# A change to a kernel

A Trainium2 kernel in Tile. Each change is traced through the code before it is run; then its result is given, and at the end why.

## The inputs

From the reference program:

~~~python
D_MODEL = 2048
BATCH = 1
SEQ = 512
DEPTH = 1
CHUNK = 64
PLE_DIM = 256
DN_HEADS = 16
DN_HEAD_DIM = 128
DN_WIDTH = DN_HEADS * DN_HEAD_DIM
SHORT_CONV = 4
CONV_CH = D_MODEL
CONV_KERNEL = 31
N_BRANCHES = 2
EPS = 1e-6
IN_SIZES = (3 * DN_WIDTH,
            DN_WIDTH,
            DN_HEADS,
            DN_HEADS,
            2 * CONV_CH,
            CONV_CH,
            N_BRANCHES * D_MODEL)
IN_COLS = sum(IN_SIZES)
kernel_name = "hybrid_gdn_conformer_streaming_block"
_drawn_inputs = setup_inputs
def setup_inputs(seed: int = 0) -> dict:
    key = jax.random.key(seed)
    ks = jax.random.split(key, 24)
    f32 = jnp.float32
    nrm = lambda k, shape, s: jax.random.normal(k, shape, f32) * s
    gain = lambda k, shape: 1.0 + 0.05 * jax.random.normal(k, shape, f32)
    dt = jnp.exp(jax.random.uniform(ks[7], (DEPTH, DN_HEADS), f32, np.log(1e-3), np.log(1e-1)))
    return {
        "x": nrm(ks[0], (BATCH, SEQ, D_MODEL), 1.0),
        "p": nrm(ks[1], (DEPTH, BATCH, SEQ, PLE_DIM), 1.0),
        "g_pre": gain(ks[2], (DEPTH, D_MODEL)),
        "w_in": nrm(ks[3], (DEPTH, D_MODEL, IN_COLS), D_MODEL ** -0.5),
        "b_gate": nrm(ks[4], (DEPTH, N_BRANCHES * D_MODEL), 0.02),
        "w_conv_qkv": nrm(ks[5], (DEPTH, SHORT_CONV, 3 * DN_WIDTH), SHORT_CONV ** -0.5),
        "a_log": jnp.log(jax.random.uniform(ks[6], (DEPTH, DN_HEADS), f32, 1.0, 16.0)),
        "dt_bias": dt + jnp.log(-jnp.expm1(-dt)),
        "g_dn_out": gain(ks[8], (DEPTH, DN_HEAD_DIM)),
        "w_dw": nrm(ks[9], (DEPTH, CONV_KERNEL, CONV_CH), CONV_KERNEL ** -0.5),
        "b_dw": nrm(ks[10], (DEPTH, CONV_CH), 0.02),
        "ln_g": gain(ks[11], (DEPTH, CONV_CH)),
        "ln_b": nrm(ks[12], (DEPTH, CONV_CH), 0.02),
        "w_br_a": nrm(ks[13], (DEPTH, DN_WIDTH, D_MODEL), DN_WIDTH ** -0.5),
        "w_br_b": nrm(ks[14], (DEPTH, CONV_CH, D_MODEL), CONV_CH ** -0.5),
        "w_out": nrm(ks[15], (DEPTH, D_MODEL, D_MODEL), D_MODEL ** -0.5),
        "g_post": gain(ks[16], (DEPTH, D_MODEL)),
        "w_ple_gate": nrm(ks[17], (DEPTH, D_MODEL, D_MODEL), D_MODEL ** -0.5),
        "w_ple_proj": nrm(ks[18], (DEPTH, PLE_DIM, D_MODEL), PLE_DIM ** -0.5),
        "g_ple": gain(ks[19], (DEPTH, D_MODEL)),
    }
def setup_inputs(seed=0):
    import zlib
    import numpy as np
    out = dict(_drawn_inputs(seed))
    spreads = {}
    factors = {'b_gate': 8.0, 'b_dw': 4.292, 'ln_g': 3.024, 'ln_b': 8.0}
    for name, (base, spread) in spreads.items():
        noise = np.random.default_rng([zlib.crc32(name.encode()), seed]).standard_normal(out[name].shape)
        drawn = base * np.exp(spread * noise) if base else spread * noise
        out[name] = __import__('jax').numpy.asarray(drawn.astype(out[name].dtype))
    for name, factor in factors.items():
        out[name] = (out[name] * factor).astype(out[name].dtype)
    return out
~~~

## The kernel

This version passes the check below. Parts that the changes do not touch are left out, as marked.

~~~python
from collections import deque
from contextlib import ExitStack
import numpy as np
import concourse.bass as bass
import concourse.tile as tile
from concourse import mybir
F32 = mybir.dt.float32
F32R = mybir.dt.float32r
AF = mybir.ActivationFunctionType
ALU = mybir.AluOpType
AX = mybir.AxisListType.X
P = 128
T = 512
NTT = T // P
D = 2048
NK = D // P
NH = 16
CHUNK = 64
EPS = 1e-6
PLE = 256
# ... lines 21 to 38 stand in the diff
V_ALOG = V_GDN + 1
V_DT = V_ALOG + NH
V_COLS = V_DT + NH
C_ID = 0
C_SWAP = 128
C_CUM = 256
# ... lines 45 to 70 left out
def _body(ctx, tc, A, out):
    nc = tc.nc
    PSUM = bass.MemoryType.PSUM
    mm = nc.tensor.matmul
    const = ctx.enter_context(tc.tile_pool(name="const", bufs=1, side="right"))
    rawp = ctx.enter_context(tc.tile_pool(name="rawp", bufs=3, side="right"))
    ring = ctx.enter_context(tc.tile_pool(name="ring", bufs=4))
    hpool = ctx.enter_context(tc.tile_pool(name="hpool", bufs=32))
    slots = ctx.enter_context(tc.tile_pool(name="slots", bufs=21, side="right"))
    small = ctx.enter_context(tc.tile_pool(name="small", bufs=2, side="right"))
    dram = ctx.enter_context(tc.tile_pool(name="dram", bufs=1, space=bass.MemoryType.DRAM))
# ... lines 82 to 84 left out
    ident = cst[:, C_ID:C_ID + P]
    half_c = const.tile([P, 8], F32, name="half_c")
    nc.gpsimd.memset(half_c, 0.5)
    mhalf_c = const.tile([P, 8], F32, name="mhalf_c")
    nc.gpsimd.memset(mhalf_c, -0.5)
    pin = tc.keep_in_program_order
    def cc(col, n=P):
        return cst[:, col:col + n]
    def vv(col, n=1):
# ... lines 94 to 99 stand in the diff
        src = prep_src.popleft()
        raw = rawp.tile([P, 1024], F32, tag="raw", name="raw", bufs=3)
        nc.sync.dma_start(raw, src)
        for q in range(2):
            rq = raw[:, q * T:(q + 1) * T]
# ... lines 105 to 111 stand in the diff
    def next_piece():
        while len(prepped) < 3 and prep_src:
            prep()
        return prepped.popleft()
    jobs = deque()
    active = []
    def spawn(gen, period, key=None):
        active.append([gen, period, period, key])
    def tick():
        for a in list(active):
            a[2] -= 1
            if a[2] <= 0:
                steps = next(a[0], "end")
                if steps == "end":
                    active.remove(a)
                else:
                    a[2] = steps or a[1]
    def finish(key=None):
        while any(key is None or a[3] == key for a in active):
            for a in list(active):
                if (key is None or a[3] == key) and next(a[0], "end") == "end":
                    active.remove(a)
    def run_jobs():
        while jobs:
            jobs.popleft()()
    gps = ctx.enter_context(tc.tile_pool(name="gps", bufs=2, space=PSUM, side="right"))
    def w_in_tile(t):
        return A["w_in"][t]
# ... lines 140 to 159 left out
    hT = []
# ... lines 161 to 173 left out
        ps = [xps.tile([P, T], F32, tag="xp", name="e_ps") for _ in range(NTT)]
# ... lines 175 to 182 left out
        for tt in range(NTT):
# ... lines 184 to 187 left out
    def load_x():
        with tc.tile_pool(name="xin", bufs=1) as xin, tc.tile_pool(name="xps", bufs=6, space=PSUM) as xps:
# ... lines 190 to 219 left out
            for k in range(NK):
                ps = xps.tile([P, T], F32, tag="xp", name="xp")
                for tt in range(NTT):
                    nc.tensor.transpose(ps[:, tt * P:(tt + 1) * P], xs[tt][:, k * P:(k + 1) * P], ident)
                hh = hpool.tile([P, T], F32R, tag="h", name="hh")
                hl = hpool.tile([P, T], F32R, tag="h", name="hl")
                nc.scalar.activation(hh, ps, AF.Copy, scale=vv(V_GPRE + k))
# ... lines 227 to 247 stand in the diff
    OPND = {"P1": "A11", "Q5": "S1", "P7": "S3", "P6": "S2", "P3": "S4", "P2": "A12", "Q4": "A22"}
    def stepper(gen, n=1):
        def f(k=None):
            for _ in range(n):
                next(gen, None)
        return f
    def z_phase():
        ctx_z = ExitStack()
        zs = ctx_z.enter_context(tc.tile_pool(name="zs", bufs=32))
        zps = ctx_z.enter_context(tc.tile_pool(name="zps", bufs=6, space=PSUM))
        S = {n: [None] * 4 for n in ("S1", "S2", "S3", "S4")}
        def tt_(dst, a, b, op):
            nc.vector.tensor_tensor(dst, a, b, op)
        def split_s(name, k2, src):
            hi = zs.tile([P, T], F32R, tag="S", name="zoh", bufs=32)
            nc.scalar.copy(hi, src)
            lo = zs.tile([P, T], F32R, tag="S", name="zol", bufs=32)
            tt_(lo, src, hi.bitcast(F32), ALU.subtract)
            S[name][k2] = (hi, lo)
        def form():
            for k2 in range(4):
# ... lines 269 to 273 left out
                s1 = slots.tile([P, T], F32, tag="s", name="zsf")
                s3_ = slots.tile([P, T], F32, tag="s", name="zsf")
# ... lines 276 to 288 left out
                for kk, c in both:
                    tt_(s1[:, c], s1[:, c], hf[kk + 8][:, LO], ALU.add)
                split_s("S4", k2, s1)
                yield
        def opnd(name, kk, t):
            if name in S:
                c = (kk % 2) * 256 + t * P
# ... lines 296 to 342 stand in the diff
                while len(sources) < 4 and entries:
                    enter()
                src = sources.popleft()
                cnt["piece"] += 1
                if cnt["piece"] % 3:
                    w = ring.tile([P, 1024], F32R, tag="w", name="w")
                    hi, lo = w[:, 0:T], w[:, T:]
                else:
                    hi, lo = [slots.tile([P, T], F32R, tag="s", name="zw") for _ in range(2)]
# ... lines 352 to 355 left out
        def run(products, side=None):
            ps = {pr: [zps.tile([P, T], F32, tag="z", name="zp") for _ in range(2)] for pr in products}
            for q in range(4):
                for pr in products:
                    for n in range(2):
                        wh, wl = piece()
                        for t in range(2):
                            lh, ll = opnd(OPND[pr], 2 * q + n, t)
                            mm(ps[pr][t], lh, wh, start=q + n == 0, stop=False)
                            mm(ps[pr][t], ll, wh, start=False, stop=False)
                            mm(ps[pr][t], lh, wl, start=False, stop=q == 3 and n == 1)
                    if side:
                        side()
# ... lines 369 to 394 stand in the diff
            for t in range(2):
                tt_(u2[t], ps["P6"][t], s1[t], ALU.add)
                tt_(d[t], s5[t], u2[t], ALU.subtract)
# ... lines 398 to 412 stand in the diff
    z_phase()
    def ba_job():
        ps = gps.tile([P, T], F32, tag="g", name="g")
        for qt in range(4):
            hi, lo = next_piece()
            both = hi_lo[id(hi)]
# ... lines 419 to 432 left out
    heads_ctx = ExitStack()
    hd = heads_ctx.enter_context(tc.tile_pool(name="hd", bufs=2))
    wps = heads_ctx.enter_context(tc.tile_pool(name="wps", bufs=2, space=PSUM))
    sps = heads_ctx.enter_context(tc.tile_pool(name="sps", bufs=4, space=PSUM))
    hp1 = heads_ctx.enter_context(tc.tile_pool(name="hp1", bufs=1))
# ... lines 438 to 460 left out
        for tt in range(NTT):
# ... lines 462 to 530 left out
        blk = hp1.tile([P, P], F32R, name="blk")
# ... lines 532 to 550 left out
            ed = hd.tile([P, 2, NTT, 64], F32, tag="W", name="E_mk", bufs=1)
# ... lines 552 to 561 left out
    o_a = [None] * NH
# ... lines 563 to 565 left out
        nc.scalar.activation(y, ps, AF.Copy, scale=vv(w0 + 3))
# ... lines 567 to 570 left out
    def evac_k(h):
        def f(ps):
            y = conv4(ps, 16 + h)
            kc = hd.tile([P, T], F32, tag="kc", name="kc", bufs=2)
            nc.scalar.activation(kc, y, AF.Silu)
            kq = hd.tile([P, NTT, 4, 64], F32, tag="kq", name="kq", bufs=4)
            nc.gpsimd.tensor_copy(kq[:, :, 0::3, :], kc.rearrange("p (t x i) -> p t x i", x=2, i=64))
            hstate[h].update(kc=kc, kq=kq)
        return f
    def evac_q(h):
        def f(ps):
            y = conv4(ps, h)
            nc.scalar.activation(hstate[h]["kq"][:, :, 1:3, :], y.rearrange("p (t x i) -> p t x i", x=2, i=64), AF.Silu)
        return f
    def evac_v(h):
        def f(ps):
            y = conv4(ps, 32 + h)
            vc = hd.tile([P, T], F32, tag="vc", name="vc", bufs=2)
            nc.scalar.activation(vc, y, AF.Silu)
            hstate[h].update(vc=vc)
        return f
    def head_scan(g, hh, G):
# ... lines 593 to 599 left out
        S = None
        for c in range(8):
# ... lines 602 to 617 left out
            if c < 7:
# ... lines 619 to 627 left out
                S = S2
# ... lines 629 to 635 left out
        for tt in range(NTT):
# ... lines 637 to 644 left out
        for tt in range(NTT):
# ... lines 646 to 649 left out
        for tt in range(NTT):
            nc.tensor.transpose(po[:, tt].rearrange("p x i -> p (x i)"), O[:, tt, :], ident)
        yield
        oa = slots.tile([P, T], F32, tag="s", name="oa")
# ... lines 654 to 656 left out
        o_a[h] = oa
    def group(g):
# ... lines 659 to 662 left out
        sq = hd.tile([P, 8], F32, tag="sq", name="sq")
        nk = hd.tile([P, 8], F32, tag="nk", name="nk")
        c_all = hd.tile([P, 8], F32, tag="c_all", name="c_all")
        W = hd.tile([P, 8, 2, 64], F32, tag="W", name="W", bufs=1)
        Ec = E.rearrange("p h t i -> p (h t) i")
        junk = hd.tile([P, P], F32, tag="junk", name="junk", bufs=1)
        heads = []
# ... lines 670 to 672 left out
        for hh, h, s4, kq, kc, vc in heads:
# ... lines 674 to 688 left out
        for hh, h, s4, kq, kc, vc in heads:
# ... lines 690 to 696 left out
        for hh, h, s4, kq, kc, vc in heads:
# ... lines 698 to 706 left out
        for hh, h, s4, kq, kc, vc in heads:
# ... lines 708 to 715 left out
        for hh, h, s4, kq, kc, vc in heads:
# ... lines 717 to 764 left out
        py = wps.tile([P, 8, 32], F32, tag="w", name="py")
# ... lines 766 to 791 left out
        while scans:
            wait = None
            for s in list(scans):
                got = next(s, "end")
                if got == "end":
                    scans.remove(s)
# ... lines 798 to 819 stand in the diff
            nc.scalar.activation(sg, ps, AF.Sigmoid)
            sg_t[i] = sg
        return f
    def dwconv(i, u):
        w0 = V_DW + i * TAPS
        y = cpool[0].tile([P, T], F32, tag=cpool[1], name="uc")
        nc.scalar.activation(y, u, AF.Identity, scale=vv(w0 + TAPS - 1), bias=vv(V_BDW + i))
        yield
        for s in range(1, TAPS):
            nc.vector.scalar_tensor_tensor(y[:, s:], u[:, 0:T - s], vv(w0 + TAPS - 1 - s), y[:, s:], ALU.mult, ALU.add)
            yield
        if i == 0:
            acc.append(slots.tile([P, T], F32, tag="s", name="acc"))
            nc.gpsimd.tensor_copy(acc[0], y)
        else:
# ... lines 835 to 877 stand in the diff
    def presum():
        for jp in range(2):
            for q in range(4):
                cs = [slice(n * T, n * T + T) for n in range(2)]
                a = [slots.tile([P, T], F32, tag="s", name="wsum") for n in range(2)]
# ... lines 883 to 895 left out
                yield from give(a, T1)
                yield from give(b, T3)
                yield from take(a, B22, True)
                yield 24
                yield from give(a, T2)
# ... lines 901 to 969 stand in the diff
            nc.scalar.activation(u, u, AF.Silu, scale=vv(V_LNG + i), bias=vv(V_LNB + i))
            yield
            if i + 3 < NK:
                load_zb(i + 3)
            nc.vector.tensor_tensor(u, u, zb[i], ALU.mult)
            uh = low(0, "uh")
            nc.scalar.copy(uh, u)
            ul = low(LOP if i < 33 - LOP else 0, "ul")
            nc.vector.tensor_tensor(ul, u, uh.bitcast(F32), ALU.subtract)
# ... lines 979 to 999 stand in the diff
    def sw_split(pool, tag, src):
        hi = pool.tile([P, T], F32R, tag=tag, name="oph")
        nc.scalar.copy(hi, src)
# ... lines 1003 to 1065 stand in the diff
    s3 = ctx.enter_context(tc.tile_pool(name="s3", bufs=20))
    fps = ctx.enter_context(tc.tile_pool(name="fps", bufs=6, space=PSUM))
    fsm = ctx.enter_context(tc.tile_pool(name="fsm", bufs=1))
    LOW, HIGH, ALL = (0, 1), (2, 3), (0, 1, 2, 3)
    SLOT, HP_, S3_ = (slots, "s"), (hpool, "h"), (s3, "s3")
    def unit(home, name, dt=F32):
        return home[0].tile([P, T], dt, tag=home[1], name=name)
    def bcast_row(src, j, home=S3_):
# ... lines 1074 to 1084 left out
    WHICH = {"P1": (WO, B11), "P2": (WO, B21), "P3": (WO, B22),
             "Q5": (sums, T1), "P6": (sums, T2), "P7": (sums, T3), "Q4": (sums, T4)}
    entries = deque()
# ... lines 1088 to 1091 left out
    def load(jp, pr, q):
        n = loads[0]
        loads[0] += 1
        if n < 3 or n % 8 in (1, 4, 7):
            raw = rawp.tile([P, 1024], F32, tag="raw", name="raw", bufs=3)
        else:
            raw = s3.tile([P, 1024], F32, tag="rw", name="rw", bufs=5)
        src, blk = WHICH[pr]
        nc.sync.dma_start(raw, src[jp, blk, q])
        sources.append(raw)
    def split_piece():
        src = sources.popleft()
        n = count[0]
        count[0] += 1
        two = []
# ... lines 1107 to 1114 left out
        hi, lo = two
# ... lines 1116 to 1127 left out
        wh, wl = piece
# ... lines 1129 to 1140 left out
        return gps.tile([P, T], F32, tag="g", name="f")
    def run(products, side=None):
        ps = {}
        for q in range(4):
            for pr in products:
                piece = next_piece_sw()
                if q == 0:
                    ps[pr] = [bank() for _ in range(2)]
                for t in range(2):
                    mms(ps[pr][t], pr, piece, q, t)
                if side:
                    side()
        return ps
    def snap(home, ps):
        t = unit(home, "snap")
        nc.scalar.copy(t, ps)
        return t
    def add(dst, a, b):
        nc.vector.tensor_tensor(dst, a, b, ALU.add)
        return dst
    def minus(dst, a, b):
        nc.vector.tensor_tensor(dst, a, b, ALU.subtract)
        return dst
# ... lines 1164 to 1170 left out
        def f(tt, n, c):
            j = 2 * jp + n
            junk = unit(S3_, "fjunk")
            nc.scalar.activation(junk, c, AF.Square, accum_out=ssm[:, tt, j:j + 1])
            nc.vector.tensor_tensor(c, c, gp[n], ALU.mult)
            x1[tt][j] = c
# ... lines 1177 to 1193 left out
    def post(tts, xr):
        rm = inv_rms(ssm[:, tts[0]:tts[0] + 2, :], f"m{tts[0]}")
        for j in range(4):
# ... lines 1197 to 1199 left out
            for k2 in (2 * j, 2 * j + 1):
# ... lines 1201 to 1204 left out
                xh = unit(HP_, "xh", F32R)
                nc.scalar.copy(xh, ps)
                xl = unit(HP_, "xl", F32R)
                nc.vector.tensor_tensor(xl, ps, xh.bitcast(F32), ALU.subtract)
                x1T[k2, tts[0] // 2] = (xh, xl)
                yield
# ... lines 1211 to 1227 stand in the diff
    ps = run(("Q5",))
    s5 = [snap(S3_, x) for x in ps["Q5"]]
# ... lines 1230 to 1247 stand in the diff
    s5 = [snap(SLOT, x) for x in ps["Q5"]]
    xr = load_x_again(LOW, HP_)
    ps = run(("P6",))
    u2 = [add(unit(SLOT, "u2"), ps["P6"][t], s1[t]) for t in range(2)]
    d = [minus(unit(SLOT, "d"), s5[t], u2[t]) for t in range(2)]
    ps = run(("P3",))
    for t in range(2):
        fin(t, 1, add(d[t], ps["P3"][t], d[t]))
    ps = run(("P2",))
    for t in range(2):
        fin(t, 0, add(s1[t], ps["P2"][t], s1[t]))
    pgen = post(LOW, xr)
    ps = run(("P7",), stepper(pgen))
    u3 = [add(u2[t], ps["P7"][t], u2[t]) for t in range(2)]
    for t in range(2):
        fin(2 + t, 1, minus(s5[t], s5[t], u3[t]))
    xr = load_x_again(HIGH, SLOT)
    prep_src.extend(A["w_ple_gate"][j, kp] for j in (0, 0, 1, 2) for kp in range(8))
    ps = run(("Q4",), stepper(pgen, 3))
    drain(pgen)
    for t in range(2):
        fin(2 + t, 0, add(u3[t], ps["Q4"][t], u3[t]))
    def gemm_tm(lhs, evac, tts=ALL, side=None):
        ps = {tt: bank() for tt in tts}
        for k in range(NK):
            wh, wl = next_piece()
            if side:
                side(k)
            for tt in tts:
                lh, ll = lhs(k, tt)
# ... lines 1278 to 1280 left out
        for tt in tts:
# ... lines 1282 to 1284 left out
        for tt in range(NTT):
            e_t4[tt][j] = unit(S3_ if j < 2 else SLOT, "e")
            nc.sync.dma_start(e_t4[tt][j], pe_dram[j, tt])
    held = []
# ... lines 1289 to 1291 left out
            hold_raw[0] = rawp.tile([P, 1024], F32, tag="raw", name="raw", bufs=3)
            nc.sync.dma_start(hold_raw[0], A["w_ple_gate"][3, k // 2])
        rq = hold_raw[0][:, (k % 2) * T:(k % 2 + 1) * T]
        if k < 14:
            pool, tag, bufs = (s3, "rw", 5) if k < 5 else (s3, "wx", 5) if k < 10 else (ring, "w", 4)
            w = pool.tile([P, 1024], F32R, tag=tag, name="wh", bufs=bufs)
# ... lines 1298 to 1305 left out
        def f(tt, ps):
            e = e_t4[tt][3]
            sg = slots.tile([P, T], F32, tag="s", name="fsg")
            for h in range(2):
                c = slice(h * 256, h * 256 + 256)
                nc.scalar.activation(sg[:, c], ps[:, c], AF.Sigmoid)
                nc.vector.tensor_tensor(e[:, c], sg[:, c], e[:, c], ALU.mult)
                junk = slots.tile([P, T], F32, tag="s", name="fjunk")
                nc.scalar.activation(junk[:, c], e[:, c], AF.Square, accum_out=ssp[:, tt, 3 + h:4 + h])
            nc.vector.tensor_tensor(sg, e, gp, ALU.mult)
            e_t4[tt][3] = sg
        return f
    def ple_evac(j, gp):
        def f(tt, ps):
            sg = slots.tile([P, T], F32, tag="s", name="fsg")
            nc.scalar.activation(sg, ps, AF.Sigmoid)
            s = e_t4[tt][j]
            nc.vector.tensor_tensor(s, sg, s, ALU.mult)
            junk = slots.tile([P, T], F32, tag="s", name="fjunk")
            nc.scalar.activation(junk, s, AF.Square, accum_out=ssp[:, tt, j:j + 1])
            nc.vector.tensor_tensor(s, s, gp, ALU.mult)
# ... lines 1327 to 1331 left out
    for _ in pgen:
# ... lines 1333 to 1342 left out
    for tt in range(NTT):
        ps = bank()
# ... lines 1345 to 1356 left out
def _cm_tiles(w, cols):
    t = np.stack([w[:, c:c + P] for c in cols])
    return np.ascontiguousarray(t.reshape(len(cols), 2, 8, P, P).transpose(0, 1, 3, 2, 4).reshape(len(cols), 2, P, 8 * P))
def _tm_tiles(w):
    k = w.shape[0] // (2 * P)
    return np.ascontiguousarray(w.reshape(k, 2, P, 4, T).transpose(3, 0, 2, 1, 4).reshape(4, k, P, 2 * T))
def _sw_tiles(w):
    t = w.reshape(2, 4, 2, P, 2, 2, T).transpose(4, 0, 5, 1, 3, 2, 6)
    t = np.stack([t[:, 0, 0], t[:, 0, 1], t[:, 1, 1], t[:, 1, 0]], axis=1)
    return np.ascontiguousarray(t.reshape(2, 4, 4, P, 2 * T))
def _cols(v):
    return v.reshape(-1, P).T
def kernel(**inputs):
    import concourse.bacc as _bacc
# ... lines 1371 to 1381 stand in the diff
        "x": np.ascontiguousarray(a["x"]),
        "pT": np.ascontiguousarray(a["p"][0].T.reshape(2, P, T)),
        "vecs": np.ascontiguousarray(vecs),
# ... lines 1385 to 1392 stand in the diff
        "g_post": np.ascontiguousarray(a["g_post"].reshape(1, D)),
        "g_ple": np.ascontiguousarray(a["g_ple"].reshape(1, D)),
    }
    nc = _bacc.Bacc("TRN2", target_bir_lowering=False, num_devices=1, dynamic_dma_scratch_size=1024)
    feed, aps = {}, {}
# ... lines 1398 to 1407 left out
~~~

## The check

Each version is built for the chip and then run in the instruction-level simulator with its race detector on. The run must end, and the outputs must be finite and agree with the reference within bounds. A version can fail by a data race, a semaphore race, a deadlock, NaN or inf, wrong values, a read of memory that it has not written, or a refusal by the build. The simulator fills memory that was never written with NaN and refuses most reads of bytes that still belong to an earlier tile. Tile gives a tile its slot at its first write; tiles of one tag take their slots in the order in which the code first writes them, while other ready work may be reordered; a deadlock over slots is found when the kernel is built.

## Change 1, to the kernel above

~~~diff
--- before.py
+++ after.py
@@ -21,18 +21,16 @@
 TAPS = 31
 LOP = 23
 HP = 4
-CP = 6
+CP = 4
 QKV_TILES = 48
 Z_TILE0 = 48
 BA_TILE = 64
 GLU_TILE0 = 65
 ZB_TILE0 = 97
-GATE_TILE0 = 113
 V_GPRE = 0
 V_CONV = V_GPRE + NK
 V_DW = V_CONV + QKV_TILES * 4
-V_BG = V_DW + NK * TAPS
-V_BDW = V_BG + 32
+V_BDW = V_DW + NK * TAPS
 V_LNG = V_BDW + NK
 V_LNB = V_LNG + NK
 V_GDN = V_LNB + NK
@@ -94,6 +92,7 @@
         return vec[:, col:col + n]
     prep_src = deque()
     prepped = deque()
+    low_part = [nc.vector]
     def prep():
         if not prep_src:
             return
@@ -105,7 +104,7 @@
             w = ring.tile([P, 1024], F32R, tag="w", name="w")
             hi, lo = w[:, 0:T], w[:, T:]
             nc.scalar.copy(hi, rq)
-            nc.vector.tensor_tensor(lo, rq, hi.bitcast(F32), ALU.subtract)
+            low_part[0].tensor_tensor(lo, rq, hi.bitcast(F32), ALU.subtract)
             hi_lo[id(hi)] = w.rearrange("p (s c) -> p s c", s=2)
             prepped.append((hi, lo))
     hi_lo = {}
@@ -227,21 +226,15 @@
                 nc.vector.scalar_tensor_tensor(hl, ps, vv(V_GPRE + k), hh.bitcast(F32), ALU.mult, ALU.subtract)
                 hT.append((hh, hl))
     z_dram = dram.tile([NH, P, NTT, P], F32, name="z_dram")
-    g_dram = dram.tile([2 * NK, P, T], F32, name="g_dram")
+    g_dram = dram.tile([2, NTT, 4, P, T], F32, name="g_dram")
     zb_dram = dram.tile([NK, P, T], F32, name="zb_dram")
-    def gate_tile(i, src=True):
-        def f(ps):
-            t = slots.tile([P, T], F32, tag="s", name="gt")
-            nc.scalar.activation(t, ps, AF.Sigmoid, bias=vv(V_BG + i))
-            nc.sync.dma_start(g_dram[i], t)
-        gemm_cm(w_in_tile(GATE_TILE0 + i) if src else None, hT, f)
-    def zb_tile(i):
+    def zb_tile(i, src=True):
         def f(ps):
             t = slots.tile([P, T], F32, tag="s", name="zb")
             nc.scalar.activation(t, ps, AF.Silu)
             nc.sync.dma_start(zb_dram[i], t)
-        gemm_cm(w_in_tile(ZB_TILE0 + i), hT, f)
-    first_src = [w_in_tile(GATE_TILE0)[0], w_in_tile(GATE_TILE0)[1]]
+        gemm_cm(w_in_tile(ZB_TILE0 + i) if src else None, hT, f)
+    first_src = [w_in_tile(ZB_TILE0)[0], w_in_tile(ZB_TILE0)[1]]
     load_x()
     LO, HI = slice(0, 256), slice(256, 512)
     B11, B12, B22, B21 = range(4)
@@ -296,47 +289,48 @@
                 return [x[:, c:c + P] for x in S[name][kk // 2]]
             c = (256 if name == "A22" else 0) + t * P
             return [x[:, c:c + P] for x in hT[kk if name == "A11" else kk + 8]]
-        WZ = A["w_z"]
+        WZ = {g: A["w_" + g] for g in ("z", "ga", "gb")}
         entries, sources, pieces = deque(), deque(), deque()
         tz = {}
         cnt = dict(load=0, piece=0)
-        def load(jp, blk, q):
+        def load(grp, jp, blk, q):
             cnt["load"] += 1
             if cnt["load"] <= 4 or cnt["load"] % 5 in (2, 4):
                 two = [slots.tile([P, T], F32, tag="s", name="zraw") for _ in range(2)]
                 for n in range(2):
-                    nc.sync.dma_start(two[n], WZ[jp, blk, q][:, n * T:(n + 1) * T])
+                    nc.sync.dma_start(two[n], WZ[grp][jp, blk, q][:, n * T:(n + 1) * T])
                 return two
             raw = rawp.tile([P, 1024], F32, tag="raw", name="raw", bufs=3)
-            nc.sync.dma_start(raw, WZ[jp, blk, q])
+            nc.sync.dma_start(raw, WZ[grp][jp, blk, q])
             return [raw[:, 0:T], raw[:, T:]]
-        def acc(t, jp, blk, q):
-            nc.gpsimd.dma_start(t, WZ[jp, blk, q], accum_op=ALU.add)
+        def acc(t, grp, jp, blk, q):
+            nc.gpsimd.dma_start(t, WZ[grp][jp, blk, q], accum_op=ALU.add)
         def parts(t):
             return [t[:, 0:T], t[:, T:]]
-        def e_a(jp, q):
-            b11, b12 = load(jp, B11, q), load(jp, B12, q)
+        def e_a(grp, jp, q):
+            b11, b12 = load(grp, jp, B11, q), load(grp, jp, B12, q)
             tz[q] = zs.tile([P, 1024], F32, tag="t", name="zt", bufs=4)
             t = parts(tz[q])
             for n in range(2):
                 tt_(t[n], b11[n], b12[n], ALU.add)
             return [b11, t]
-        def e_b(jp, q):
-            b22, b12 = load(jp, B22, q), load(jp, B12, q)
+        def e_b(grp, jp, q):
+            b22, b12 = load(grp, jp, B22, q), load(grp, jp, B12, q)
             t = parts(tz[q])
             for n in range(2):
                 tt_(t[n], t[n], b22[n], ALU.add)
                 tt_(b12[n], b12[n], b22[n], ALU.add)
             return [t, b12, b22]
-        def e_c(jp, q):
-            acc(tz[q], jp, B21, q)
-            return [load(jp, B21, q), parts(tz[q])]
-        for jp in range(2):
-            for e in (e_a, e_b, e_c):
-                entries.extend((e, jp, q) for q in range(4))
+        def e_c(grp, jp, q):
+            acc(tz[q], grp, jp, B21, q)
+            return [load(grp, jp, B21, q), parts(tz[q])]
+        for grp in WZ:
+            for jp in range(2):
+                for e in (e_a, e_b, e_c):
+                    entries.extend((e, grp, jp, q) for q in range(4))
         def enter():
-            e, jp, q = entries.popleft()
-            for src in e(jp, q):
+            e, *where = entries.popleft()
+            for src in e(*where):
                 sources.extend(src)
         def piece():
             while len(pieces) < 4 and (sources or entries):
@@ -369,26 +363,41 @@
             return ps
         def unit_s(name):
             return slots.tile([P, T], F32, tag="s", name=name)
-        def fin(tt, j, c):
+        def fin(grp, tt, j, c):
+            if grp != "z":
+                nc.scalar.activation(c, c, AF.Sigmoid)
+                nc.sync.dma_start(g_dram["ga gb".split().index(grp), tt, j], c)
+                return
             nc.scalar.activation(c, c, AF.Silu)
             cv = c.rearrange("p (h d) -> p h d", d=P)
             for a in (0, 64):
                 nc.sync.dma_start(z_dram[4 * j:4 * j + 4, 64 - a:128 - a, tt, :].rearrange("h p d -> p h d"), cv[a:a + 64])
+        def bias_rows(grp, jp):
+            rows = [unit_s("zbias") for _ in range(2)]
+            for n in range(2):
+                c = ("ga gb".split().index(grp) * 4 + 2 * jp + n) * T
+                nc.scalar.dma_start(rows[n], A["b_gate"][:, c:c + T].broadcast_to([P, T]))
+            tt_(rows[1], rows[1], rows[0], ALU.add)
+            return rows
         gen = form()
-        gate_tile(0, False)
+        zb_tile(0, False)
         for i in range(1, FILL):
             if i == FILL - 1:
                 jobs.extend([enter, enter])
-            gate_tile(i)
+            zb_tile(i)
         spawn(gen, 7, "form")
         run_jobs()
-        for jp in range(2):
+        for grp, jp in [(g, n) for g in WZ for n in range(2)]:
+            rows = None if grp == "z" else bias_rows(grp, jp)
             ps = run(("P1", "Q5"), stepper(gen, 2))
             s1, s5 = [], []
-            for home, pr in ((s1, "P1"), (s5, "Q5")):
+            for n, (home, pr) in enumerate(((s1, "P1"), (s5, "Q5"))):
                 for t in range(2):
                     home.append(unit_s("zsn"))
-                    nc.scalar.copy(home[t], ps[pr][t])
+                    if rows:
+                        tt_(home[t], ps[pr][t], rows[n], ALU.add)
+                    else:
+                        nc.scalar.copy(home[t], ps[pr][t])
             ps = run(("P6", "P7", "P3"))
             d = [unit_s("zd") for _ in range(2)]
             u2 = [unit_s("zu") for _ in range(2)]
@@ -398,15 +407,15 @@
                 tt_(u2[t], ps["P7"][t], u2[t], ALU.add)
             for t in range(2):
                 tt_(d[t], ps["P3"][t], d[t], ALU.add)
-                fin(t, 2 * jp + 1, d[t])
+                fin(grp, t, 2 * jp + 1, d[t])
                 tt_(s5[t], s5[t], u2[t], ALU.subtract)
-                fin(2 + t, 2 * jp + 1, s5[t])
+                fin(grp, 2 + t, 2 * jp + 1, s5[t])
             ps = run(("P2", "Q4"))
             for t in range(2):
                 tt_(s1[t], ps["P2"][t], s1[t], ALU.add)
-                fin(t, 2 * jp, s1[t])
+                fin(grp, t, 2 * jp, s1[t])
                 tt_(u2[t], ps["Q4"][t], u2[t], ALU.add)
-                fin(2 + t, 2 * jp, u2[t])
+                fin(grp, 2 + t, 2 * jp, u2[t])
         finish("form")
         ctx_z.close()
     FILL = 5
@@ -798,22 +807,13 @@
                 else:
                     wait = got
             yield wait
-    rest = deque([lambda i=i: zb_tile(i) for i in range(NK)] + [lambda i=i: gate_tile(i) for i in range(FILL, NK)]
-                 + [lambda i=i: gate_tile(NK + i) for i in range(NK)])
-    for g in range(NH // 2):
-        pair = (2 * g, 2 * g + 1)
-        for h in pair:
-            gemm_cm(w_in_tile(16 + h), hT, evac_k(h))
-            gemm_cm(w_in_tile(h), hT, evac_q(h))
-            gemm_cm(w_in_tile(32 + h), hT, evac_v(h))
-        jobs.append(lambda g=g: spawn(group(g), HP, "heads"))
-        for _ in range(2):
-            rest.popleft()()
     u_t = [None] * NK
     done = [0]
     acc = []
     sg_t = {}
     cpool = [slots, "s"]
+    ups = None
+    waiting = deque()
     def evac_glu_b(i):
         def f(ps):
             sg = cpool[0].tile([P, T], F32, tag=cpool[1], name="sg")
@@ -835,43 +835,26 @@
             nc.gpsimd.tensor_tensor(acc[0], acc[0], y, ALU.add)
         nc.sync.dma_start(u_dram[i], y)
         done[0] += 1
+    def convs():
+        while done[0] < NK:
+            if waiting:
+                yield from dwconv(*waiting.popleft())
+            else:
+                yield
     def evac_glu_a(i):
         def f(ps):
-            u = sg_t.pop(i)
-            nc.vector.tensor_tensor(u, ps, u, ALU.mult)
-            spawn(dwconv(i, u), CP)
+            sg = sg_t.pop(i)
+            u = ups.tile([P, T], F32, tag="u", name="up") if ups else sg
+            nc.vector.tensor_tensor(u, ps, sg, ALU.mult)
+            waiting.append((i, u))
         return f
+    def glu_b(i):
+        gemm_cm(w_in_tile(GLU_TILE0 + 16 + i), hT, evac_glu_b(i))
+    def glu_a(i):
+        gemm_cm(w_in_tile(GLU_TILE0 + i), hT, evac_glu_a(i))
     def glu_pair(i):
-        gemm_cm(w_in_tile(GLU_TILE0 + 16 + i), hT, evac_glu_b(i))
-        gemm_cm(w_in_tile(GLU_TILE0 + i), hT, evac_glu_a(i))
-    mixed = [None] * NK
-    gate_b = [None] * NK
-    for i in range(4):
-        rest.popleft()()
-    glu_pair(0)
-    run_jobs()
-    finish("heads")
-    heads_ctx.close()
-    s2_ctx = ExitStack()
-    lop = s2_ctx.enter_context(tc.tile_pool(name="lop", bufs=LOP))
-    s2 = s2_ctx.enter_context(tc.tile_pool(name="s2", bufs=40 - LOP))
-    cpool[:] = [s2, "s2"]
-    def low(n, name, dt=F32R):
-        return lop.tile([P, T], dt, tag="lop", name=name) if n < LOP else s2.tile([P, T], dt, tag="s2", name=name)
-    oT = []
-    def split_oa():
-        for h in range(NH):
-            oh = low(2 * h, "oh")
-            nc.scalar.copy(oh, o_a[h])
-            ol = low(2 * h + 1, "ol")
-            nc.vector.tensor_tensor(ol, o_a[h], oh.bitcast(F32), ALU.subtract)
-            oT.append((oh, ol))
-            yield
-    spawn(split_oa(), 7, "oa")
-    def evac_ya(i):
-        def f(ps):
-            nc.vector.tensor_tensor(mixed[i], ps, mixed[i], ALU.mult)
-        return f
+        glu_b(i)
+        glu_a(i)
     WO = A["w_out"]
     T1, T2, T3, T4 = range(4)
     sums = dram.tile([2, 4, 4, P, 1024], F32, name="wo_sums")
@@ -901,69 +884,130 @@
                 yield from take(a, B21, True)
                 yield 24
                 yield from give(a, T4)
-    def load_gate(i):
-        mixed[i] = slots.tile([P, T], F32, tag="s", name="gt")
-        nc.sync.dma_start(mixed[i], g_dram[i])
-    rest.popleft()()
-    glu_pair(1)
+    rest = deque([lambda i=i: zb_tile(i) for i in range(FILL, NK)] + [f for i in range(2) for f in (lambda i=i: glu_b(i), lambda i=i: glu_a(i))])
+    for g in range(NH // 2):
+        pair = (2 * g, 2 * g + 1)
+        for h in pair:
+            gemm_cm(w_in_tile(16 + h), hT, evac_k(h))
+            gemm_cm(w_in_tile(h), hT, evac_q(h))
+            gemm_cm(w_in_tile(32 + h), hT, evac_v(h))
+        jobs.append(lambda g=g: spawn(group(g), HP, "heads"))
+        if g == 0:
+            jobs.append(lambda: spawn(presum(), 13, "presum"))
+        for _ in range(2):
+            if rest:
+                rest.popleft()()
+    mixed = [[None] * 4 for _ in range(NTT)]
+    gate_b = [[None] * 4 for _ in range(NTT)]
+    jobs.append(lambda: spawn(convs(), CP, "convs"))
+    for i in range(2, 5):
+        glu_pair(i)
+    run_jobs()
+    finish("heads")
+    heads_ctx.close()
+    s2_ctx = ExitStack()
+    lop = s2_ctx.enter_context(tc.tile_pool(name="lop", bufs=LOP))
+    s2 = s2_ctx.enter_context(tc.tile_pool(name="s2", bufs=40 - LOP))
+    yps = s2_ctx.enter_context(tc.tile_pool(name="yps", bufs=4, space=PSUM))
+    ups = s2_ctx.enter_context(tc.tile_pool(name="ups", bufs=2, space=PSUM))
+    cpool[:] = [s2, "s2"]
+    low_part[0] = nc.gpsimd
+    def low(n, name, dt=F32R):
+        return lop.tile([P, T], dt, tag="lop", name=name) if n < LOP else s2.tile([P, T], dt, tag="s2", name=name)
+    oT = []
+    def split_oa():
+        for h in range(NH):
+            oh = low(2 * h, "oh")
+            nc.scalar.copy(oh, o_a[h])
+            ol = low(2 * h + 1, "ol")
+            nc.vector.tensor_tensor(ol, o_a[h], oh.bitcast(F32), ALU.subtract)
+            oT.append((oh, ol))
+            yield
+    spawn(split_oa(), 7, "oa")
+    branch_ps = {}
+    def branch(W, j, q, lhs, evac, side=None):
+        prep_src.extend([W[j, 2 * q], W[j, 2 * q + 1]])
+        def job():
+            if q == 0:
+                branch_ps[j] = [yps.tile([P, T], F32, tag="y", name="yp") for _ in range(NTT)]
+            ps = branch_ps[j]
+            for k in range(4 * q, 4 * q + 4):
+                wh, wl = next_piece()
+                if side:
+                    side(k)
+                for tt in range(NTT):
+                    b = slice(tt * P, (tt + 1) * P)
+                    lh, ll = lhs[k]
+                    mm(ps[tt], lh[:, b], wh, start=k == 0, stop=False)
+                    tick()
+                    mm(ps[tt], lh[:, b], wl, start=False, stop=False)
+                    tick()
+                    mm(ps[tt], ll[:, b], wh, start=False, stop=k == NK - 1)
+                    tick()
+            if q == 3:
+                for tt in range(NTT):
+                    evac(j, tt, ps[tt])
+        jobs.append(job)
+    def evac_ya(j, tt, ps):
+        nc.vector.tensor_tensor(mixed[tt][j], ps, mixed[tt][j], ALU.mult)
+    def load_gate(j):
+        for tt in range(NTT):
+            mixed[tt][j] = slots.tile([P, T], F32, tag="s", name="gt")
+            nc.sync.dma_start(mixed[tt][j], g_dram[0, tt, j])
+    ya = [(j, q) for j in range(4) for q in range(4)]
+    def next_ya():
+        j, q = ya.pop(0)
+        if q == 1:
+            jobs.append(lambda: load_gate(j))
+        branch(A["w_br_a"], j, q, oT, evac_ya)
+    glu_pair(5)
     jobs.append(lambda: finish("oa"))
-    for i in range(3):
-        jobs.append(lambda i=i: load_gate(i))
-    jobs.append(lambda: spawn(presum(), 10, "presum"))
-    nglu = 2
-    for i in range(NK):
-        gemm_cm(A["w_br_a"][i], oT, evac_ya(i))
-        if i + 3 < NK:
-            jobs.append(lambda i=i: load_gate(i + 3))
-        if i + 5 < NK:
-            rest.popleft()()
-        if nglu < NK:
-            glu_pair(nglu)
-            nglu += 1
+    for i in range(6, NK):
+        glu_pair(i)
+        next_ya()
     uT = [None] * NK
     zb = [None] * NK
     ones = cc(C_ONES)
+    def hp(name):
+        return hpool.tile([P, T], F32, tag="h", name=name)
     def layer_norm():
-        while done[0] < NK:
-            yield
         for i in range(NK):
-            u_t[i] = s2.tile([P, T], F32, tag="s2", name="ur")
+            while done[0] <= i:
+                yield
+            u_t[i] = hp("ur")
             nc.sync.dma_start(u_t[i], u_dram[i])
-            yield 3
-        pm = lps.tile([P, T], F32, tag="l", name="mean_ps")
+            yield 1
+        low_part[0] = nc.vector
+        pm = ups.tile([P, T], F32, tag="u", name="sum_ps")
         mm(pm, ones, acc[0], start=True, stop=True)
-        mean = low(0, "mean", F32)
-        nc.vector.tensor_scalar(mean, pm, 1.0 / D, None, ALU.mult)
-        acc2 = low(0, "acc2", F32)
+        mean = ups.tile([P, T], F32, tag="u", name="mean_ps")
+        nc.scalar.activation(mean, pm, AF.Copy, scale=1.0 / D)
+        acc2 = hp("acc2")
+        yield 6
         for i in range(NK):
             u = u_t[i]
             nc.vector.tensor_tensor(u, u, mean, ALU.subtract)
-            sq = low(0, "lsq", F32) if i else acc2
+            sq = hp("lsq") if i else acc2
             nc.scalar.activation(sq, u, AF.Square)
             if i:
                 nc.vector.tensor_tensor(acc2, acc2, sq, ALU.add)
-            yield 12
-        yield
-        pvr = lps.tile([P, T], F32, tag="l", name="var_ps")
+            yield 6
+        pvr = ups.tile([P, T], F32, tag="u", name="var_ps")
         for tt in range(NTT):
             mm(pvr[:, tt:tt + 1], acc2[:, tt * P:(tt + 1) * P], ones[:, 0:1], start=True, stop=True)
-        yield
         var = lnp.tile([P, NTT], F32, name="var")
         nc.vector.tensor_scalar(var, pvr[:, 0:NTT], 1.0 / D, EPS, ALU.mult, ALU.add)
         rst = lnp.tile([P, NTT], F32, name="rst")
         nc.gpsimd.tensor_tensor(rst, var, mhalf_c[:, 0:NTT], ALU.pow)
-        dg = low(0, "dg", F32)
+        dg = hp("dg")
         for tt in range(NTT):
             nc.vector.tensor_scalar(dg[:, tt * P:(tt + 1) * P], ident, rst[:, tt:tt + 1], None, ALU.mult)
-        yield
-        yield
-        prs = lps.tile([P, T], F32, tag="l", name="rstd_ps")
-        mm(prs, ones, dg, start=True, stop=True)
-        rstd = low(0, "rstd", F32)
-        nc.scalar.copy(rstd, prs)
         for i in range(3):
             load_zb(i)
-        yield
+        yield 12
+        rstd = ups.tile([P, T], F32, tag="u", name="rstd_ps")
+        mm(rstd, ones, dg, start=True, stop=True)
+        yield 6
         for i in range(NK):
             u = u_t[i]
             nc.vector.tensor_tensor(u, u, rstd, ALU.mult)
@@ -979,21 +1023,19 @@
             uT[i] = (uh, ul)
             yield
     def load_zb(i):
-        zb[i] = low(0, "zb", F32)
+        zb[i] = hp("zb")
         nc.sync.dma_start(zb[i], zb_dram[i])
-    jobs.append(lambda: spawn(layer_norm(), 7))
-    while rest:
-        rest.popleft()()
-    mixT = [None] * NK
-    def evac_yb(i):
-        def f(ps):
-            gt = gate_b[i]
-            nc.vector.tensor_tensor(gt, ps, gt, ALU.mult)
-            m = mixed[i]
-            nc.vector.tensor_tensor(m, m, gt, ALU.add)
-            added.add(i)
-        return f
-    added = set()
+    norm = layer_norm()
+    jobs.append(lambda: spawn(norm, 4, "norm"))
+    while ya:
+        next_ya()
+    added = [0] * 4
+    def evac_yb(j, tt, ps):
+        gt = gate_b[tt][j]
+        nc.vector.tensor_tensor(gt, ps, gt, ALU.mult)
+        m = mixed[tt][j]
+        nc.vector.tensor_tensor(m, m, gt, ALU.add)
+        added[j] += 1
     AW = {n: [None] * 4 for n in ("A11", "S1", "S2", "S3", "S4")}
     CC = [None] * 8
     Sf = {}
@@ -1003,63 +1045,80 @@
         lo = pool.tile([P, T], F32R, tag=tag, name="opl")
         nc.vector.tensor_tensor(lo, src, hi.bitcast(F32), ALU.subtract)
         return hi, lo
+    cm = {}
     def halves(k2):
         for n in range(2):
             yield 2 * k2 + n, slice(n * 256, n * 256 + 256)
-    def combine(k2):
+    def turned(kk):
+        ps = gps.tile([P, T], F32, tag="g", name="tp")
+        for tt in range(NTT):
+            c = (kk % 4) * P
+            nc.tensor.transpose(ps[:, tt * P:(tt + 1) * P], mixed[tt][kk // 4][:, c:c + P], ident)
+        return ps
+    def combine_low(k2):
+        while added[k2 // 2] < NTT:
+            yield
         ah = hpool.tile([P, T], F32R, tag="h", name="ah")
         al = hpool.tile([P, T], F32R, tag="h", name="al")
+        s3_ = slots.tile([P, T], F32, tag="s", name="sf")
+        for kk, c in halves(k2):
+            ps = turned(kk)
+            yield 2
+            cm[kk] = slots.tile([P, T], F32, tag="s", name="cm")
+            nc.scalar.copy(cm[kk], ps)
+            nc.scalar.copy(ah[:, c], cm[kk][:, LO])
+            nc.vector.tensor_tensor(al[:, c], cm[kk][:, LO], ah[:, c].bitcast(F32), ALU.subtract)
+            nc.vector.tensor_tensor(s3_[:, c], cm[kk][:, LO], cm[kk][:, HI], ALU.subtract)
+            yield
+        AW["A11"][k2] = (ah, al)
+        Sf[k2] = s3_
+    def combine_high(k2):
+        while added[k2 // 2 + 2] < NTT:
+            yield
+        two = [turned(kk + 8) for kk, _ in halves(k2)]
+        yield 2
         s1 = slots.tile([P, T], F32, tag="s", name="sf")
+        for ps, (kk, c) in zip(two, halves(k2)):
+            CC[kk] = sw_split(hpool, "h", ps)
+        yield
+        for ps, (kk, c) in zip(two, halves(k2)):
+            nc.vector.tensor_tensor(s1[:, c], cm[kk][:, HI], ps[:, HI], ALU.subtract)
+        AW["S1"][k2] = sw_split(hpool, "h", s1)
+        yield
         for kk, c in halves(k2):
-            while not (kk in added and kk + 8 in added):
-                yield
-            nc.vector.tensor_tensor(s1[:, c], mixed[kk][:, HI], mixed[kk + 8][:, HI], ALU.subtract)
-            nc.scalar.copy(ah[:, c], mixed[kk][:, LO])
-            nc.vector.tensor_tensor(al[:, c], mixed[kk][:, LO], ah[:, c].bitcast(F32), ALU.subtract)
-            yield
-        AW["A11"][k2] = (ah, al)
-        AW["S1"][k2] = sw_split(hpool, "h", s1)
-        yield
-        s3_ = slots.tile([P, T], F32, tag="s", name="sf")
-        s4 = slots.tile([P, T], F32, tag="s", name="sf")
-        for kk, c in halves(k2):
-            nc.vector.tensor_tensor(s3_[:, c], mixed[kk][:, LO], mixed[kk][:, HI], ALU.subtract)
-            nc.vector.tensor_tensor(s1[:, c], s1[:, c], mixed[kk][:, LO], ALU.subtract)
-        yield
-        for kk, c in halves(k2):
-            nc.vector.tensor_tensor(s4[:, c], mixed[kk + 8][:, LO], s1[:, c], ALU.add)
+            nc.vector.tensor_tensor(s1[:, c], s1[:, c], cm[kk][:, LO], ALU.subtract)
         AW["S2"][k2] = sw_split(slots, "s", s1)
         yield
-        AW["S4"][k2] = sw_split(slots, "s", s4)
-        Sf[k2] = s3_
-        yield
-        for kk, c in halves(k2):
-            CC[kk] = sw_split(hpool, "h", mixed[kk + 8])
-            yield
+        for ps, (kk, c) in zip(two, halves(k2)):
+            nc.vector.tensor_tensor(s1[:, c], ps[:, LO], s1[:, c], ALU.add)
+        AW["S4"][k2] = sw_split(slots, "s", s1)
+        yield
     def split_mixed():
-        for k2 in range(4):
-            yield from combine(k2)
+        for part, k2 in ((combine_low, 0), (combine_low, 1), (combine_high, 0), (combine_high, 1),
+                         (combine_low, 2), (combine_low, 3), (combine_high, 2), (combine_high, 3)):
+            yield from part(k2)
     def split_s3():
         for k2 in range(4):
             AW["S3"][k2] = sw_split(s3, "s3", Sf.pop(k2))
             yield
-    order = [k + 8 * n for k in range(8) for n in range(2)]
-    def load_gate_b(i):
-        gate_b[i] = s2.tile([P, T], F32, tag="s2", name="gb")
-        nc.sync.dma_start(gate_b[i], g_dram[NK + i])
-    jobs.append(finish)
-    for n in range(3):
-        jobs.append(lambda n=n: load_gate_b(order[n]))
-    for n, i in enumerate(order):
-        if n + 3 < NK:
-            jobs.append(lambda n=n: load_gate_b(order[n + 3]))
-        if n == 6:
+    def load_gate_b(j):
+        for tt in range(NTT):
+            gate_b[tt][j] = s2.tile([P, T], F32, tag="s2", name="gb")
+            nc.sync.dma_start(gate_b[tt][j], g_dram[1, tt, j])
+    def wanted(k):
+        while uT[min(k + 1, NK - 1)] is None:
+            next(norm)
+    mix = split_mixed()
+    for n, j in enumerate((0, 2, 1, 3)):
+        for q in range(4):
+            if q == 1:
+                jobs.append(lambda j=j: load_gate_b(j))
+            branch(A["w_br_b"], j, q, uT, evac_yb, wanted if n == 0 else None)
+        if n == 0:
+            jobs.append(lambda: finish())
             jobs.append(lambda: spawn(mix, 10, "mix"))
-        gemm_cm(A["w_br_b"][i], uT, evac_yb(i))
-    mix = split_mixed()
     lnp_ctx = ExitStack()
     lnp = lnp_ctx.enter_context(tc.tile_pool(name="lnp", bufs=1))
-    lps = lnp_ctx.enter_context(tc.tile_pool(name="lps", bufs=2, space=PSUM))
     run_jobs()
     lnp_ctx.close()
     s2_ctx.close()
@@ -1211,17 +1270,21 @@
     def drain(gen):
         for _ in gen:
             pass
-    for jp, prs in ((0, ("P1", "P2", "Q5", "P6", "P3", "P7", "Q4")), (1, ("P1", "Q5", "P6", "P3", "P2", "P7", "Q4"))):
+    for jp, prs in ((0, ("P1", "P7")), (1, ("P1",)), (0, ("P2", "Q5", "P6", "P3", "Q4")), (1, ("Q5", "P6", "P3", "P2", "P7", "Q4"))):
         entries.extend((jp, pr, q) for pr in prs for q in range(4))
     def opening():
+        yield from split_s3()
         yield from mix
-        yield from split_s3()
     gen = opening()
-    ps = run(("P1",), stepper(gen, 4))
-    drain(gen)
+    ps = run(("P1",), stepper(gen))
     s1 = [snap(S3_, x) for x in ps["P1"]]
     gp = [bcast_row(A["g_post"], j) for j in (0, 1)]
     fin = out_fin(0, gp)
+    ps = run(("P7",), stepper(gen, 2))
+    s7 = [snap(SLOT, x) for x in ps["P7"]]
+    ps = run(("P1",), stepper(gen, 3))
+    drain(gen)
+    s1b = [snap(HP_, x) for x in ps["P1"]]
     ps = run(("P2",))
     for t in range(2):
         fin(t, 0, add(unit(S3_, "c11"), ps["P2"][t], s1[t]))
@@ -1230,18 +1293,16 @@
     ps = run(("P6",))
     u2 = [add(s1[t], ps["P6"][t], s1[t]) for t in range(2)]
     d = [minus(unit(S3_, "d"), s5[t], u2[t]) for t in range(2)]
+    u3 = [add(u2[t], s7[t], u2[t]) for t in range(2)]
+    for t in range(2):
+        fin(2 + t, 1, minus(s5[t], s5[t], u3[t]))
     ps = run(("P3",))
     for t in range(2):
         fin(t, 1, add(d[t], ps["P3"][t], d[t]))
-    ps = run(("P7",))
-    u3 = [add(u2[t], ps["P7"][t], u2[t]) for t in range(2)]
-    for t in range(2):
-        fin(2 + t, 1, minus(s5[t], s5[t], u3[t]))
     ps = run(("Q4",))
     for t in range(2):
         fin(2 + t, 0, add(u3[t], ps["Q4"][t], u3[t]))
-    ps = run(("P1",))
-    s1 = [snap(SLOT, x) for x in ps["P1"]]
+    s1 = s1b
     gp = [bcast_row(A["g_post"], j) for j in (2, 3)]
     fin = out_fin(1, gp)
     ps = run(("Q5",))
@@ -1371,11 +1432,11 @@
     from concourse.bass_utils import run_bass_kernel_spmd as _run
     a = {k: np.asarray(v)[0] for k, v in inputs.items()}
     w_in = a["w_in"]
-    cols = [c * P for c in range(64)] + [8192] + [8224 + c * P for c in range(80)]
+    cols = [c * P for c in range(64)] + [8192] + [8224 + c * P for c in range(48)]
     conv = a["w_conv_qkv"].reshape(4, QKV_TILES, P).transpose(2, 1, 0).reshape(P, QKV_TILES * 4)
     dw = a["w_dw"].reshape(TAPS, NK, P).transpose(2, 1, 0).reshape(P, NK * TAPS)
     vecs = np.concatenate([
-        _cols(a["g_pre"]), conv, dw, _cols(a["b_gate"]), _cols(a["b_dw"]), _cols(a["ln_g"]), _cols(a["ln_b"]),
+        _cols(a["g_pre"]), conv, dw, _cols(a["b_dw"]), _cols(a["ln_g"]), _cols(a["ln_b"]),
         a["g_dn_out"].reshape(P, 1), np.broadcast_to(a["a_log"], (P, NH)), np.broadcast_to(a["dt_bias"], (P, NH)),
     ], axis=1)
     arrays = {
@@ -1385,8 +1446,11 @@
         "consts": _constants(),
         "w_in": _cm_tiles(w_in, cols),
         "w_z": _sw_tiles(w_in[:, Z_TILE0 * P:(Z_TILE0 + NH) * P]),
-        "w_br_a": _cm_tiles(a["w_br_a"], [c * P for c in range(NK)]),
-        "w_br_b": _cm_tiles(a["w_br_b"], [c * P for c in range(NK)]),
+        "w_ga": _sw_tiles(w_in[:, 14368:14368 + D]),
+        "w_gb": _sw_tiles(w_in[:, 14368 + D:14368 + 2 * D]),
+        "b_gate": np.ascontiguousarray(a["b_gate"].reshape(1, 2 * D)),
+        "w_br_a": _tm_tiles(a["w_br_a"]),
+        "w_br_b": _tm_tiles(a["w_br_b"]),
         "w_out": _sw_tiles(a["w_out"]),
         "w_ple_gate": _tm_tiles(a["w_ple_gate"]),
         "w_ple_proj": _tm_tiles(a["w_ple_proj"])[:, 0],
~~~

### Trace

1. Hunks in order.
   - Constants: CP 6 to 4; V_BG and GATE_TILE0 go.
   - `low_part` selects the engine for the low split in `prep`.
   - `g_dram` becomes [2, 4, 4, P, T]; the FILL tiles become zb tiles.
   - The z phase loops over z, ga, gb, and `bias_rows` takes two tag "s" slots.
   - The convolutions become one generator `convs`; `presum` moves into the heads phase.
   - The branch GEMMs become token-major in `yps` (4 banks); `ups` (2 banks) holds GLU outputs and norm rows.
   - Norm scratch moves to tag "h"; `mixed` is transposed in `turned`.
   - The final products are reordered, with new snapshots `s7` and `s1b`. Host arrays change to match.

2. Columns. The tile list is 64 + 1 + 48 = 113, so GLU is 65..96 and zb 97..112. Column sizes 6144 + 2048 + 16 + 16 + 4096 + 2048 give 14368, the offset of `w_ga`; `w_gb` starts D later. The host `vecs` drops b_gate exactly where V_BG went. `first_src` and `zb_tile(0, False)` both name tile 97. The indices agree.

3. Does the bias reach each quadrant once? Call the rows r0 and r1; the code makes `rows[1]` = r0+r1. s1 carries r0, s5 carries r0+r1.
   - P2 + s1 gives r0 for j = 2jp.
   - u2 = P6 + s1 carries r0, so d = s5 − u2 carries r1 for j = 2jp+1.
   - s5 − u2 after P7 carries r1.
   - u2 + Q4 carries r0.
   All four are right. Each `tt_(home[t], ps[pr][t], rows[n], ALU.add)` has one PSUM input.

4. z phase trips: entries are 3 groups × 2 jp × 3 stages × 4 q = 72, and the runs consume in that order. `tz[q]` is remade at each `e_a`, with four buffers for four q. Long-lived slots are 4 snapshots + 4 of d and u2, with rows freed at the snapshots, before d and u2 are written. The bias adds no larger peak. `zps` 6 + `gps` 2 = 8 banks.

5. Heads phase slots (21). `rest` has 11 zb tiles + 4 GLU steps, guarded by `if rest`. Assume 48 ticks per GEMM; the body of `gemm_cm` is left out. Convs start at tick 0 after `glu_a(1)`, with 31 yields × 4 = 124 ticks each. In `finish("heads")`, after tick 288: u2, u3, u4, y2, acc = 5, plus 16 `o_a` = 21. At tick 240 sg4 makes 6 + 14 `o_a` = 20, and conv 1 already holds its y1 and needs no later slot to end and free u1 and y1. Presum has about 2700 ticks for eight trips; its yields are partly left out. Nothing printed shows a cycle.

6. `ups` has two banks, so can u7 block for ever? u5 is written near 384, u6 near 480, u7 near 624, while conv 5 starts near 624 and ends near 748. Thus u7 waits for u5's release. Conv 5 reads u5 and y5, and y5 comes from `s2`: 17 slots less 9 of oT leave 8 for a few sg and y. None of it needs u7, and ready work can be reordered ahead of the waiting write. It closes as a stall. The conv instruction `scalar_tensor_tensor(y[:, s:], u[:, 0:T - s], ...)` reads one PSUM tensor, which VectorE may do; `acc` on GpSimd uses SBUF only.

7. Branch accumulation: the four `yps` tiles stay across q = 0..3, with `start=k == 0` and `stop=k == NK - 1`, one bank per token tile. The Trainium skill's PSUM page says a `first_mm` clears the bits of its whole bank × quadrants; each tt owns its bank, so interleaved GLU and transposes clear nothing of it. `_tm_tiles` gives [4, 8, P, 1024], and `W[j, 2q]`, `W[j, 2q+1]` yield k = 4q..4q+3, matching `lhs[k]`. Gates load at q = 1 and are used at q = 3. Banks: 4 + 2 + 2 = 8.

8. Can `wanted` spin because `layer_norm` waits on convs? It calls only `next(norm)`. Conv 15 ends near 4 + 124·16 = 1988; u15 exists near 1776. The last ya job ends near 288 + 96 + 10·144 + 6·48 = 2112. So all 16 convs are done first, by about 124 ticks. Afterwards `uT` fills before each k, and `finish()` copes with the partly stepped norm.

9. Norm storage. `hp` tiles use the 32 h slots after the last GLU reads hT: 16 rows + acc2, squares, dg and at most four zb. lop: 16 uh + 6 ul = 22 of 23. s2: 10 ul + 4 gate_b = 14 of 17. `ups` order sum, mean, var, rstd: each third tile needs only the one two back, already finished. `lnp` is opened before the `run_jobs` that executes norm.

10. Combine slots. mixed 16; low(0) adds 3 = 19; low(1) adds s3_ and cm2 = 21; `turned(3)` frees four of mixed before cm3, giving 18. High(0) peaks at 21 and high(1) leaves 18. Low(2) makes 21, then cm6 wants a 22nd. Does that lock? `turned(7)` frees mixed column 1; it needs the other gps bank, free once cm5 is copied, and no slot. Its transposes can go ahead of cm6, so this closes, given the stated reordering.

11. `opening` does `split_s3` first, and `Sf.pop(k2)` needs low(2) and low(3). They start when added[1] is 4, about tick 384 of 576, and take roughly 50 ticks of the remaining 192. Present in time. P1 then makes four side calls, so S3[0..3] are ready for P7.

12. Final order: entries give P1, P7 (jp 0), P1 (jp 1), P2, Q5, P6, P3, Q4, then jp 1's Q5, P6, P3, P2, P7, Q4, as the runs ask. d is taken from u2 before `u3` adds s7. Slots: 16 of S2 and S4 + s7 is 18; high(2) peaks at 19, before s7 is written. `s1b` takes h slots after A11's last use. Its two tiles stay as x1 beside 16 CC and later xh and xl, but Q4 frees four CC tiles per q, so the extra pair is served. Lines of `post` and of the piece homes are left out.

13. `low_part` on GpSimd subtracts three SBUF operands, legal since no PSUM is touched. `turned` transposes F32 into an F32 bank, and `sw_split` from PSUM passes one PSUM input each time.

14. Weighing: no wrong index, operand or missing writer was found. The riskiest new access is the `ups` write of u7 over u5's bank, along with the full 21-slot tag "s"; conv 5's independence of u7 and `turned(7)`'s independence of cm6 close them. The residual risk is a slot deadlock in lines left out. The forecast is a pass.

Verdict before the run: it passes the check (chance of passing: 73 in 100).

### Result

The version deadlocked.

~~~text
DeadlockException: Deadlock detected!
Tile xh_20437 (needed by I-20438, InstTensorCopy from kernel.py::1265) is waiting for a slot of tag 'h' of pool 'hpool' (bufs=32); all of that tag's slots are held by snap_19219, snap_19221, xh_20029, xh_20054, xh_20125, xh_20134, xh_20157, xh_20166, xh_20189, xh_20198, xh_20268, xh_20291, xh_20322, xh_20337, xh_20368, xh_20391, xh_20422, xl_20031, xl_20056, xl_20127, xl_20136, xl_20159, xl_20168, xl_20191, xl_20200, xl_20270, xl_20293, xl_20324, xl_20339, xl_20370, xl_20393, xl_20424.
Tile w_20913 (needed by I-20914, InstTensorCopy from kernel.py::106) is waiting for a slot of tag 'w' (without tag= or offset=, a tile's tag is its name) of pool 'ring' (bufs=4); all of that tag's slots are held by w_20623, w_20626, w_20881, w_20884.
Tile raw_21037 (needed by I-21038, InstDMACopy from kernel.py::1354) is waiting for a slot of tag 'raw' (without tag= or offset=, a tile's tag is its name) of pool 'rawp' (bufs=3); all of that tag's slots are held by raw_20911, raw_20989, raw_21029.
If the tiles on a line above must be live at the same time, raise bufs= for their tag or give some of them another tag.
  line 1467, in kernel: with tile.TileContext(nc) as tc:
~~~

## Trying a fix

The first line says `xh_20437` waits for tag "h", whose 32 slots are two snaps, fifteen `xh` and fifteen `xl`. `post` makes a pair for each of eight `k2` and two token halves, so `x1T` wants 32 tiles. The two snaps are likely `s1b`, which the change put in `HP_`. `s1 = s1b` carries them to `fin(t, 0, add(s1[t], ps["P2"][t], s1[t]))`, and `fin` stores that same tile in `x1[tt][j]`, so they outlive the last pair. Before the change this snapshot lay in `SLOT`. The freed CC tiles of step 12 are already counted here. The "w" and "raw" lines likely follow from the stalled projection. The result needs a home outside "h"; writing it to `SLOT` at P2 ends the snapshots there, without an extra copy. `s7` is only read, and no other lasting result is in "h".

~~~diff
--- before.py
+++ after.py
@@ -1317,5 +1317,5 @@
     ps = run(("P2",))
     for t in range(2):
-        fin(t, 0, add(s1[t], ps["P2"][t], s1[t]))
+        fin(t, 0, add(unit(SLOT, "c12"), ps["P2"][t], s1[t]))
     pgen = post(LOW, xr)
     ps = run(("P7",), stepper(pgen))
~~~

After P2 the two snapshots have no reader left, so all 32 "h" slots can go to the pairs of `x1T`. The new `c12` tiles add two "s" tiles only from P2 on, when P6 and P3 have released S2 and S4; the kernel before the change held two there from its snapshot onward. The sum is unchanged. The main risk is a later stall or race that this deadlock hid, in token-major or norm code. Chance of passing: 85 in 100.

The patched version passed the check.

The run confirms that moving the jp 1 P2 result to `SLOT` clears the deadlock and that tag "s" has room for it; the patched version was not run on a chip. The patch cures the fault for the check. It gives up two "s" slots from P2 on and keeps the early P1. Copying `s1b` to `SLOT` at `s1 = s1b` is another place, untested. The two snaps are `s1b`, the only `snap` into `HP_` in the printed code. The message shows them still held when the sixteenth `xh` waits, while the last use of `x1` that keeps them lies in left-out lines. The reading of the "w" and "raw" lines rests on left-out lines too.

## Why change 1 failed

The rule comes from the message: the tiles of a tag that must be live together cannot exceed its `bufs`. An in-place add passes a snapshot's slot on to the result, so a short-lived home becomes a long-lived one. Before change 1 the line was safe because `s1 = [snap(SLOT, x) for x in ps["P1"]]` kept that pair in `slots`, which left the whole of tag "h" to `x1T`.

On a chip. The build stops while the instructions are being ordered, so no program exists and nothing reaches a chip.

The trace in hindsight. Step 12 went wrong. It named the tiles: "Its two tiles stay as x1 beside 16 CC and later xh and xl, but Q4 frees four CC tiles per q, so the extra pair is served." It took the slots freed by CC to be enough and never formed the total of `xh` and `xl`.

The printed loops of `post`, its two token halves, `bufs=32`, the in-place `add(s1[t], ps["P2"][t], s1[t])` and `x1[tt][j] = c` give that total. The removed `snap(SLOT, x)` showed that the pair had newly moved to tag "h".

Step 14 looked for the risk in `ups` and in the full tag "s"; the message names neither. It did name a slot deadlock as the residual risk, but placed it in the lines left out, while the lines that give the sum are printed.

To carry over. When a change moves a snapshot to another pool, follow it through in-place adds to its last holder, and add it to the largest set of tiles that the tag must hold later, not only to those it meets on arrival.
